# A change to a kernel

A Trainium2 kernel in raw Bass. Each change is traced through the code before it is run; then its result is given, and at the end why.

## The inputs

From the reference program:

~~~python
D_MODEL = 1024
BATCH = 1
SEQ = 512
DEPTH = 1
DEC_BATCH = 8
DEC_SEQ = 1
PAST_LEN = 4096
PAGE_SIZE = 128
FOX_HEADS = 8
FOX_HEAD_DIM = 64
FOX_WIDTH = FOX_HEADS * FOX_HEAD_DIM
Q_BLOCK = 128
FORGET_BIAS_INIT = 3.0
GDN_HEADS = 4
GDN_HEAD_DIM = 128
GDN_WIDTH = GDN_HEADS * GDN_HEAD_DIM
CONV_WIDTH = 4
CONV_CH = 3 * GDN_WIDTH
CHUNK = 64
D_FF = 2816
EPS = 1e-6
SPLIT_SIZES = (FOX_WIDTH, FOX_WIDTH, FOX_WIDTH, FOX_HEADS, CONV_CH, GDN_HEADS, GDN_HEADS, GDN_WIDTH, D_MODEL, D_MODEL)
P_IN = 3 * FOX_WIDTH + FOX_HEADS + CONV_CH + 2 * GDN_HEADS + GDN_WIDTH + 2 * D_MODEL
kernel_name = "fox_gdn_parallel_macaron_step"
~~~

The reference program's inputs, by name, type and shape:

~~~text
x_prompt: float32 [1, 512, 1024]
x_sample: float32 [8, 1, 1024]
cache_k: float32 [1, 320, 128, 8, 64]
cache_v: float32 [1, 320, 128, 8, 64]
cache_logf: float32 [1, 320, 128, 8]
state_gdn: float32 [1, 8, 4, 128, 128]
state_conv: float32 [1, 8, 3, 1536]
page_table: int32 [8, 32]
ffn1_norm_pre: float32 [1, 1024]
ffn1_w_gate: float32 [1, 1024, 2816]
ffn1_w_up: float32 [1, 1024, 2816]
ffn1_w_down: float32 [1, 2816, 1024]
ffn1_norm_post: float32 [1, 1024]
mix_norm_pre: float32 [1, 1024]
w_in: float32 [1, 1024, 5648]
fox_forget_bias: float32 [1, 8]
gdn_conv_w: float32 [1, 4, 1536]
gdn_dt_bias: float32 [1, 4]
gdn_a_log: float32 [1, 4]
gdn_out_norm: float32 [1, 128]
w_branch_fox: float32 [1, 512, 1024]
w_branch_gdn: float32 [1, 512, 1024]
w_out: float32 [1, 1024, 1024]
mix_norm_post: float32 [1, 1024]
ffn2_norm_pre: float32 [1, 1024]
ffn2_w_gate: float32 [1, 1024, 2816]
ffn2_w_up: float32 [1, 1024, 2816]
ffn2_w_down: float32 [1, 2816, 1024]
ffn2_norm_post: float32 [1, 1024]
~~~

## The kernel

This version passes the check below. Parts that the changes do not touch are left out, as marked.

~~~python
from contextlib import ExitStack
import numpy as np
import concourse.bass as bass
from concourse import mybir
F32 = mybir.dt.float32
F32R = mybir.dt.float32r
I32 = mybir.dt.int32
ALU = mybir.AluOpType
ACT = mybir.ActivationFunctionType
AX = mybir.AxisListType
P = 128
D = 1024
KD = D // P
SEQ = 512
NS = 8
T = SEQ + NS
HT = T // 2
FF = 2816
KF = FF // P
NKD = KF // 2
# ... lines 21 to 23 left out
DH = 64
GH = 4
C = 64
# ... lines 27 to 30 left out
V_PRE1, V_POST1, V_PREM, V_POSTM, V_PRE2, V_POST2, V_GDN, V_CONV, V_BIAS, V_ALOG, V_SIGN = (
    0, 8, 16, 24, 32, 40, 48, 49, 97, 98, 99)
NVEC = 100
# ... lines 34 to 37 left out
def program(nc, a):
    ctx = ExitStack()
    with ctx:
        start_of = {}
        def sb(name, shape, dt=F32, scope=ctx):
            start_of[name] = -(-nc.sbuf_base // 32) * 32
            return scope.enter_context(nc.sbuf_tensor(name, shape, dt))
        def over(name, shape, dt, tensor, skip=0):
            return nc.alloc_sbuf_tensor_at(name, shape, dt, offset=start_of[tensor] + 4 * skip)
        def sem(name):
            return ctx.enter_context(nc.semaphore(name))
# ... lines 49 to 51 left out
        vecs = sb("vecs", [P, NVEC])
        w_raw = sb("w_raw", [P, 2, NKD, P])
        w_high = sb("w_high", [P, 2, NKD, P], F32R)
        w_low = sb("w_low", [P, 2, NKD, P], F32R)
        psum = ctx.enter_context(nc.psum_tensor("psum", [P, 8, 512], F32))
        def pair(g):
            return psum[:, 2 * g:2 * g + 2, 0:HT]
        def halves(t):
            return t.rearrange("p (h t) -> p h t", h=2)
        loaded = [sem("block_loaded0"), sem("block_loaded1")]
        high_done = sem("block_high_done")
        low_done = sem("block_low_done")
        block_used = sem("block_used")
        s_in = sem("inputs_loaded")
        x_in = [sem(f"x_loaded{k}") for k in range(KD)]
        s_out = sem("outputs_stored")
        count = {"block": 0, "out": 0, "in": 0}
        def load_block(eng, dram, i, n, u, nk):
            if not isinstance(n, int) or n >= 2:
                eng.wait_ge(low_done, n - 1)
            eng.dma_start(w_raw[:, u, 0:nk, :].rearrange("p k m -> p (k m)"),
                          dram[ds(i), :, :].rearrange("a p k -> p (a k)")).then_inc(loaded[u], 16)
        def load_first(eng, dram, n0, nk):
            for u in range(2):
                load_block(eng, dram, u, n0 + u, u, nk)
        def load_stream(eng, dram, blocks, n0, nk, first=True):
            if first:
                load_first(eng, dram, n0, nk)
            with eng.Fori(1, blocks // 2) as i:
                for u in range(2):
                    load_block(eng, dram, i * 2 + u, i * 2 + (n0 + u), u, nk)
        def split_high(act, n, u, nk, guard=True):
            act.wait_ge(loaded[u], (n - u) * 8 + 16)
            if guard:
                act.wait_ge(block_used, n - 1)
            act.activation(w_high[:, u, 0:nk, :], w_raw[:, u, 0:nk, :], ACT.Copy).then_inc(high_done, 1)
        def split_low(dve, n, u, nk):
            dve.wait_ge(high_done, n + 1)
            dve.tensor_tensor(w_low[:, u, 0:nk, :], w_raw[:, u, 0:nk, :],
                              w_high[:, u, 0:nk, :].bitcast(F32), ALU.subtract).then_inc(low_done, 1)
        def block_products(pe, n, u, ks, banks, high, low, k0, start, stop, done=None,
                           by_chunk=None):
            pe.wait_ge(low_done, n + 1)
            last = ks[-1]
            tok = [slice(h * HT, (h + 1) * HT) for h in range(2)]
            out = [psum[:, 2 * banks + h, 0:HT] for h in range(2)]
            for j, k in enumerate(ks):
                s = start and j == 0
                e = stop and k == last
                if by_chunk is not None:
                    pe.wait_ge(by_chunk[0], by_chunk[1] + k + 1)
                for h in range(2):
                    pe.matmul(out[h], w_high[:, u, k, :], high[:, k0 + j, tok[h]], start=s, stop=False)
                for h in range(2):
                    pe.matmul(out[h], w_high[:, u, k, :], low[:, k0 + j, tok[h]], start=False, stop=False)
                for h in range(2):
                    mm = pe.matmul(out[h], w_low[:, u, k, :], high[:, k0 + j, tok[h]], start=False, stop=e)
            mm.then_inc(done if done is not None else block_used, 1)
        norm_sq = sem("norm_squares")
        norm_sum = sem("norm_sum")
        norm_root = sem("norm_root")
        norm_rec = sem("norm_factor")
        sq = sb("sq", [P, 2, T])
        root = sb("root", [P, T])
        factor = sb("factor", [P, T])
        norms = [0]
        def square(act, src, k, n, u=None):
            u = k % 2 if u is None else u
            if n or not isinstance(k, int) or k >= 2:
# ... lines 121 to 132 stand in the diff
                square(act, x[:, k, :], k, n)
                if k in (2, 4):
                    split_high(act, block_n + k // 4, k // 4, KD)
            factor_act(act, n)
        def square_sum(pe, k, n, u, start=False, stop=False):
            pe.wait_ge(norm_sq, k + (n * KD + 1))
            for h in range(2):
                mm = pe.matmul(psum[:, 6 + h, 0:HT], ones[:, :], sq[:, u, h * HT:(h + 1) * HT],
                               start=start, stop=stop)
            mm.then_inc(norm_sum, 1)
        def norm_pe(pe, n):
            if n:
# ... lines 145 to 152 stand in the diff
        h_low_done = sem("h_low_done")
        hcount = [0]
        def scaled_dve(dve, vcol, h_high, h_low, n, m0):
            dve.wait_ge(norm_rec, n + 1)
            for k in range(KD):
                if k >= 2:
                    dve.wait_ge(h_low_done, m0 + k - 1)
                dve.scalar_tensor_tensor(out=h_f[:, k % 2, :], in0=x[:, k, :], scalar=vecs[:, vcol + k:vcol + k + 1],
                                         in1=factor[:, :], op0=ALU.mult, op1=ALU.mult).then_inc(h_ready, 1)
                if k >= 1:
                    low_of(dve, h_high, h_low, m0, k - 1)
            low_of(dve, h_high, h_low, m0, KD - 1)
        def low_of(dve, h_high, h_low, m0, k):
            dve.wait_ge(h_high_done, m0 + k + 1)
            dve.tensor_tensor(h_low[:, k, :], h_f[:, k % 2, :], h_high[:, k, :].bitcast(F32),
# ... lines 168 to 174 stand in the diff
        x_new = sem("x_updated")
        def residual_dve(dve, y, vcol, weight, n, r0):
            dve.wait_ge(norm_rec, n + 1)
            for k in range(KD):
                if k >= 2:
                    dve.wait_ge(x_new, r0 + k - 1)
                dve.scalar_tensor_tensor(out=res_tmp[:, k % 2, :], in0=y[:, k, :], scalar=vecs[:, vcol + k:vcol + k + 1],
                                         in1=factor[:, :], op0=ALU.mult, op1=ALU.mult).then_inc(res_scaled, 1)
# ... lines 183 to 194 stand in the diff
            m0 = hcount[0]
            f0 = which * KF
            y0 = which * KD
            r0 = norms[0] // 2 * KD
            with ExitStack() as scope:
                h_high = sb(f"h_high{which}", [P, KD, T], F32R, scope)
                h_low = sb(f"h_low{which}", [P, KD, T], F32R, scope)
                a_high = sb(f"a_high{which}", [P, KF, T], F32R, scope)
                a_low = sb(f"a_low{which}", [P, KF, T], F32R, scope)
                sg = sb(f"silu{which}", [P, 2, T], F32, scope)
                af = sb(f"hidden{which}", [P, 2, T], F32, scope)
                y = over(f"y{which}", [P, KD, T], F32, f"h_high{which}")
                block = scope.enter_context(nc.Block())
# ... lines 208 to 219 stand in the diff
                    if store:
                        for k in range(KD):
                            sp.wait_ge(x_new, r0 + k + 1)
                            sp.dma_start(a["o_y"][:, k, :], x[:, k, :]).then_inc(s_out, 16)
                        count["out"] += KD
                        sp.wait_ge(s_out, 16 * count["out"])
                @block.gpsimd
# ... lines 227 to 250 stand in the diff
                                       af[:, u:u + 1, :], ACT.Copy).then_inc(hid_high, 1)
                    def body(m, tail=False):
                        for u in range(2):
                            nk = NKD if tail and u == 1 else KD
                            split_high(act, m * 2 + (n0 + 2 * u + 2), 0, nk)
                            silu(m + u, u)
                            split_high(act, m * 2 + (n0 + 2 * u + 3), 1, nk)
                            high(m + u, u)
                    body(0)
                    with act.Fori(1, KF // 2 - 1) as i:
                        body(i * 2)
                    body(KF - 2, tail=True)
                    def down(m, tail=False):
                        for u in range(2):
# ... lines 265 to 267 left out
                            act.wait_ge(block_used, m * 2 + (nb + 2 * u + 2))
                            if isinstance(m, int):
                                dst = y[:, m + u, :]
                                dst = halves(dst)
                            else:
                                dst = y[:, ds(m + u), :].rearrange("p a (h t) -> p (a h) t", h=2)
                            square(act, pair(u), m + u, norm_n + 1, u)
                            act.activation(dst, pair(u), ACT.Copy).then_inc(y_copied, 1)
                    with act.Fori(0, KD // 2 - 1) as i:
                        down(i * 2)
                    down(KD - 2, tail=True)
                    factor_act(act, norm_n + 1)
                    if which == 0:
                        next_norm_act(act, norm_n + 2, r0, nb + 2 * KD)
                @block.vector
# ... lines 283 to 297 stand in the diff
                                              ALU.mult).then_inc(hid_f, 1)
                            dve.wait_ge(hid_high, m + (f0 + u + 1))
                            mm = m + u
                            at = slice(mm, mm + 1) if isinstance(mm, int) else ds(mm)
                            dve.tensor_tensor(a_low[:, at, :], af[:, u:u + 1, :], a_high[:, at, :].bitcast(F32),
                                              ALU.subtract).then_inc(hid_low, 1)
                    body(0)
                    with dve.Fori(1, KF // 2 - 1) as i:
                        body(i * 2)
                    body(KF - 2, tail=True)
                    def down(m, tail=False):
                        for u in range(2):
                            if not (tail and u == 1):
                                split_low(dve, m * 2 + (nb + 2 * u + 2), 0, NKD)
                                split_low(dve, m * 2 + (nb + 2 * u + 3), 1, NKD)
                    with dve.Fori(0, KD // 2 - 1) as i:
                        down(i * 2)
                    down(KD - 2, tail=True)
                    dve.wait_ge(y_copied, y0 + KD)
                    residual_dve(dve, y, v_post, 0.5, norm_n + 1, r0)
                    if which == 0:
                        split_low(dve, nb + 2 * KD, 0, KD)
                        split_low(dve, nb + 2 * KD + 1, 1, KD)
# ... lines 321 to 338 stand in the diff
                    def down(m, first=False):
                        for u in range(2):
                            if not first:
                                pe.wait_ge(y_copied, m + (y0 + u - 1))
                            block_products(pe, m * 2 + (nb + 2 * u), 0, range(NKD), u, a_high, a_low, 0, True, False)
                            block_products(pe, m * 2 + (nb + 2 * u + 1), 1, range(NKD), u, a_high, a_low, NKD, False, True)
                            if not (first and u == 0):
                                square_sum(pe, m + (u - 1), norm_n + 1, 1 - u, start=first)
                    down(0, first=True)
                    with pe.Fori(1, KD // 2) as i:
                        down(i * 2)
                    square_sum(pe, KD - 1, norm_n + 1, 1, stop=True)
# ... lines 351 to 355 left out
        def mixer():
            mix = ctx.enter_context(ExitStack())
            proj = sb("proj", [P, SLOTS, T], F32, mix)
            rows = sb("rows", [96, T], F32, mix)
            cum = sb("cum", [96, SEQ], F32, mix)
            onew = sb("gdn_new", [P, GH * NS], F32, mix)
            start_of["branch"] = -(-nc.sbuf_base // 32) * 32
            h_high = sb("mix_h_high", [P, KD, T], F32R, mix)
            h_low = sb("mix_h_low", [P, KD, T], F32R, mix)
            fox_o = (over("fox_high", [P, 4, T], F32R, "branch"), over("fox_low", [P, 4, T], F32R, "branch", 4 * T))
            gdn_o = (over("gdn_high", [P, 4, T], F32R, "branch", 8 * T), over("gdn_low", [P, 4, T], F32R, "branch", 12 * T))
            x_back = sem("x_reloaded")
# ... lines 368 to 375 stand in the diff
            NB = NPROJ + 16
            R, J = 2, 4
            NG = PAGES // 4
            NQ = SEQ // P
            NI = GH * NS
# ... lines 381 to 511 left out
            with ExitStack() as scope:
# ... lines 513 to 662 left out
                def _(pool):
# ... lines 664 to 676 left out
                    def keep(n):
                        pool.wait_ge(lin_out, n + 1)
                        pool.dma_start(a["spill"][n - Z0, :, :], spill[:, n % 2, :]).then_inc(spilled[n % 2], 16)
                    pool.wait_ge(idx_done, 1)
                    for n in range(8):
                        if n:
# ... lines 683 to 689 stand in the diff
                    pool.wait_ge(small_dve, 8)
                    pool.dma_start(a["o_logf"], rows[0:HEADS, :]).then_inc(stored, 16)
                    pool.wait_ge(stored, 16)
                    pool.memset(cr[:, :].bitcast(F32), 0.0).then_inc(cr_zero, 1)
                    pool.wait_ge(tails, 9)
                    pool.dma_start(a["o_tail"], tail[:, :, :]).then_inc(stored, 16)
# ... lines 696 to 712 left out
                    pool.wait_ge(block_used, n0 + NB)
# ... lines 714 to 744 left out
                def _(act):
                    scaled_act(act, h_high, m0)
                    act.wait_ge(small_in, 32)
                    act.activation(w16_high[:, :, :], w16[:, :, :], ACT.Copy).then_inc(small_act, 1)
                    def block_out(n):
# ... lines 750 to 752 left out
                        act.wait_ge(block_used, n0 + n + 1)
                        if n < Z0:
                            if n == 10:
                                act.wait_ge(small_dve, 8)
                            act.activation(halves(proj[:, slot_of(n), :]), pair(u), ACT.Copy).then_inc(lin_out, 1)
                        else:
# ... lines 759 to 761 left out
                            act.activation(halves(spill[:, u, :]), pair(u), func).then_inc(lin_out, 1)
                    def small_steps():
                        act.wait_ge(small_dve, 3)
                        act.activation(wl[:, :], wl[:, :], ACT.Exp).then_inc(small_act, 1)
                        act.activation(coef[:, :], vecs[0:96, V_ALOG:V_ALOG + 1], ACT.Exp).then_inc(small_act, 1)
                        act.activation(wb[64:96, :], wz[64:96, :], ACT.Exp, scale=-1.0).then_inc(small_act, 1)
                        act.wait_ge(small_act, 2)
                        act.activation(wl[:, :], wl[:, :], ACT.Ln, bias=1.0).then_inc(small_act, 1)
                    def conv_silu(c):
                        act.wait_ge(cs, 4 * c + 4)
                        act.activation(cv[:, c, 0:SEQ], cv[:, c, 0:SEQ], ACT.Silu).then_inc(silu_done, 1)
# ... lines 773 to 780 left out
                    def length_factor(half):
                        act.wait_ge(l_root, 4 * half + 4)
                        act.activation(lb[:, :, :], lb[:, :, :], ACT.Exp, scale=-0.5).then_inc(l_exp, 1)
# ... lines 784 to 791 left out
                    def prob_copy(r, g):
                        act.wait_ge(pt_pe, NG * r + g + 1)
                        act.activation(sc[:, g * 512:(g + 1) * 512], psum[:, 3 if r else 4 + g % 2, :], ACT.Copy).then_inc(pt_act, 1)
                    for n in range(NB):
# ... lines 796 to 800 left out
                        if n == 9:
                            act.wait_ge(fin, 32)
                            act.activation(sel[:, :, :], sel_raw[:, :, :], ACT.Copy)
                            act.activation(causal[:, :], causal_raw[:, :], ACT.Copy).then_inc(sel_done, 1)
# ... lines 805 to 827 left out
                        if n == 17:
# ... lines 829 to 831 left out
                            act.activation(cv[:, :, new], cnew[:, :, :], ACT.Silu).then_inc(silu_done, 1)
# ... lines 833 to 836 left out
                        if n == 20:
# ... lines 838 to 841 left out
                            act.activation(ssr[:, :, :], ssr[:, :, :], ACT.Exp, scale=-0.5).then_inc(sl_root, 1)
                            act.wait_ge(small_dve, 8)
                            act.activation(erow[32:64, :], rows[32:64, new], ACT.Exp).then_inc(decay_new, 1)
# ... lines 845 to 857 left out
                    act.activation(ident_r[:, :], ident[:, :], ACT.Copy).then_inc(ident_done, 1)
                    act.wait_ge(gb_zero, 1)
                    act.activation(gbr[32:36, 0, :], cum[32:36, :], ACT.Copy)
                    act.activation(gbr[64:68, 1, :], cum[64:68, :], ACT.Copy).then_inc(parts_high, 1)
                    act.wait_ge(levels_in, 32)
                    act.activation(mask_r[:, :], mask[:, :], ACT.Copy).then_inc(parts_high, 1)
                    for u in range(2):
                        act.wait_ge(spilled[u], 16 * (NB - Z0) // 2)
                    def gdn_step(kind, i):
                        if kind == "spread":
# ... lines 868 to 870 left out
                            act.activation(eg[:, :], psum[:, 5, :], ACT.Exp).then_inc(p_act, 1)
# ... lines 872 to 877 left out
                            act.activation(el[:, :], el[:, :], ACT.Exp).then_inc(p_act, 1)
                        elif kind == "turn":
                            for n, dst in enumerate((vbt, kbt, kht)):
                                act.wait_ge(p_turn, 3 * i + n + 1)
                                act.activation(dst[:, i, :], psum[:, (7, 5, 6)[n], :], ACT.Copy).then_inc(p_tok, 1)
                        elif kind == "inverse":
                            act.wait_ge(l_pe, i + 1)
                            act.activation(dm[:, i, :], psum[:, 5 + i % 3, :], ACT.Copy).then_inc(l_act, 1)
                        elif kind == "level" and i < HL:
# ... lines 887 to 889 left out
                            act.activation(tmp[:, i % GH, :], psum[:, 5, :], ACT.Copy).then_inc(l_act, 1)
                        elif kind == "solve":
                            act.wait_ge(w_pe, HL + i + 1)
                            act.activation(vbt[:, i, :], psum[:, 6, :], ACT.Copy).then_inc(w_act, 1)
                            act.activation(dm[:, i, :], psum[:, 7, :], ACT.Copy).then_inc(w_act, 1)
                        elif kind == "update" and i % 2:
                            p = i // 2
                            act.wait_ge(c_out, p + 1)
                            act.activation(cv[:, 0:GH, p * P:(p + 1) * P], psum[:, 7, :].rearrange("p (h k) -> p h k", h=GH),
                                           ACT.Copy).then_inc(c_copy, 1)
                    def exp(t):
# ... lines 901 to 904 left out
                        act.activation(prb[:, t % 2, 0:S], psum[:, t % 2, 0:S], ACT.Exp, bias=stat[:, t, 0:1],
                                       scale=DH ** -0.5, accum_out=stat[:, t, 1:2]).then_inc(f_exp, 1)
                    def turned(t):
# ... lines 908 to 911 left out
                        act.activation(prt[:, t % 2, 0:S], psum[:, t % 2, 0:S], ACT.Copy).then_inc(ft_copy, 1)
                    def out(c):
                        act.wait_ge(fo_turn, c + 1)
                        act.activation(fox_high[:, c, 0:SEQ], psum[:, 2, :], ACT.Copy).then_inc(fo_high, 1)
                    def gated_log(h, n):
                        act.wait_ge(z_sum, n + 1)
                        act.activation(inv4[:, h, 0:SEQ], psum[:, 5 + h % 2, :], ACT.Ln, bias=eps_col[:, 0:1],
                                       scale=1.0 / P).then_inc(z_root, 1)
                    for t in range(N + 2):
# ... lines 921 to 938 left out
                        if t == N - 1:
# ... lines 940 to 946 left out
                            act.activation(inv4[:, :, new], by_head(psum[:, 7, 0:NI]), ACT.Ln, bias=eps_col[:, 0:1],
                                           scale=1.0 / P).then_inc(z_root, 1)
                        if t == N:
# ... lines 950 to 952 left out
                            for h in (0, 2):
                                act.activation(inv4[:, h:h + 2, :], inv4[:, h:h + 2, :], ACT.Exp, scale=-0.5).then_inc(z_inv, 1)
                        if t == N + 1:
                            act.wait_ge(so_copy, R)
                            act.activation(fox_high[:, :, SEQ:T], so[:, :, :], ACT.Copy).then_inc(so_copy, 1)
                            for h in range(GH):
                                act.wait_ge(z_dve, h + 1)
                                act.activation(gdn_high[:, h, :], cv[:, h, :], ACT.Copy).then_inc(z_high, 1)
                    out(3)
                @block.vector
                def _(dve):
                    scaled_dve(dve, V_PREM, h_high, h_low, norm_n, m0)
                    dve.wait_ge(ptb_loaded, 16 * 9)
                    for r in range(R):
                        dve.scalar_tensor_tensor(out=idx[:, r, :], in0=ptb[:, r, :], scalar=float(HEADS),
                                                 in1=hrow[:, :].broadcast_to([P, PAGES]), op0=ALU.mult,
                                                 op1=ALU.add).then_inc(idx_done, 1)
                    dve.wait_ge(small_act, 1)
                    dve.tensor_tensor(w16_low[:, :, :], w16[:, :, :], w16_high[:, :, :].bitcast(F32),
                                      ALU.subtract).then_inc(small_dve, 1)
# ... lines 973 to 975 left out
                    dve.wait_ge(h_low_done, m0 + KD)
                    dve.tensor_scalar(halves(wz[:, :]), psum[0:96, 4:6, 0:HT], vecs[0:96, V_BIAS:V_BIAS + 1],
                                      vecs[0:96, V_SIGN:V_SIGN + 1], ALU.add, ALU.mult).then_inc(small_dve, 1)
# ... lines 979 to 984 left out
                    dve.scalar_tensor_tensor(out=wsum[:, :], in0=wz[:, :], scalar=0.0, in1=wl[:, :],
                                             op0=ALU.max, op1=ALU.add).then_inc(small_dve, 1)
                    dve.tensor_scalar(wb[64:96, :], wb[64:96, :], 1.0, None, ALU.add).then_inc(small_dve, 1)
# ... lines 988 to 993 left out
                    dve.tensor_tensor_scan(cum[:, :], starts[:, :], rows[:, 0:SEQ], 0.0, ALU.mult,
                                           ALU.add).then_inc(small_dve, 1)
# ... lines 996 to 1007 left out
                    def forgets(r):
# ... lines 1009 to 1014 left out
                        dve.tensor_tensor_scan(sc[:, 0:PAGES * P], ones[:, 0:1].broadcast_to([P, PAGES * P]),
                                               sc[:, 0:PAGES * P], 0.0, ALU.mult, ALU.add).then_inc(scan_dve, 1)
                    def forget_parts():
# ... lines 1018 to 1020 left out
                        dve.scalar_tensor_tensor(out=cr[32:40, :], in0=cum[0:8, :], scalar=-DH ** 0.5,
                                                 in1=cr[0:8, :].bitcast(F32), op0=ALU.mult,
                                                 op1=ALU.subtract).then_inc(cr_low, 1)
                    def take_scores(r, g):
# ... lines 1025 to 1027 left out
                        dve.scalar_tensor_tensor(out=sc[:, at], in0=psum[:, key_bank[r][g], :], scalar=DH ** -0.5,
                                                 in1=sc[:, at], op0=ALU.mult, op1=ALU.add).then_inc(sc_dve, 1)
# ... lines 1030 to 1037 left out
                    def peak_scores(r):
                        nb = (NG + 2) * r + NG
                        dve.wait_ge(nbias, nb)
                        dve.tensor_reduce(st[:, r, NM:NM + 1], st[:, r, MX:MX + NG], AX.X, ALU.max).then_inc(nbias, 1)
                        dve.wait_ge(nbias, nb + 1)
# ... lines 1043 to 1054 left out
                    def probs_sum(r):
                        dve.wait_ge(p_exp, (NG + 1) * (r + 1))
                        dve.tensor_reduce(st[:, r, RI:RI + 1], st[:, r, RS:RS + NG], AX.X, ALU.add).then_inc(p_sum, 1)
                        dve.wait_ge(p_sum, 3 * r + 1)
                        dve.tensor_tensor(st[:, r, RI:RI + 1], st[:, r, RI:RI + 1], st[:, r, PN:PN + 1],
                                          ALU.add).then_inc(p_sum, 1)
                        dve.wait_ge(p_sum, 3 * r + 2)
                        dve.reciprocal(st[:, r, RI:RI + 1], st[:, r, RI:RI + 1]).then_inc(p_sum, 1)
                    def masked(r):
# ... lines 1064 to 1070 left out
                        dve.tensor_tensor(om_r[:, :], om_r[:, :], psum[:, 4 if r else 6, :], ALU.add).then_inc(om_done, 1)
# ... lines 1072 to 1079 left out
                    def conv(c):
# ... lines 1081 to 1089 left out
                        for d in range(1, 4):
                            dve.wait_ge(cs, 4 * c + d)
                            dve.scalar_tensor_tensor(out=dst[:, d:SEQ], in0=src[:, 0:SEQ - d], scalar=w[:, 3 - d:4 - d],
                                                     in1=dst[:, d:SEQ], op0=ALU.mult, op1=ALU.add).then_inc(cs, 1)
                    def conv_new():
# ... lines 1095 to 1101 left out
                        for i in range(3):
# ... lines 1103 to 1106 left out
                            dve.tensor_tensor(cnew[:, :, :], cnew[:, :, :], tap[:, :, :], ALU.add).then_inc(c_new, 1)
# ... lines 1108 to 1265 left out
                    def low(c):
# ... lines 1267 to 1362 left out
                    for h in range(GH):
                        dve.wait_ge(z_high, h + 1)
                        dve.tensor_tensor(gdn_low[:, h, :], cv[:, h, :], gdn_high[:, h, :].bitcast(F32),
                                          ALU.subtract).then_inc(z_low, 1)
                    low(3)
                @block.tensor
                def _(pe):
                    def products(n):
# ... lines 1371 to 1373 left out
                        block_products(pe, n + n0, u, range(KD), u, h_high, h_low, 0, True, True,
                                       by_chunk=(h_low_done, m0) if n == 0 else None)
                    def small_products():
                        pe.wait_ge(small_dve, 1)
                        for h in range(2):
                            tok = slice(h * HT, (h + 1) * HT)
# ... lines 1380 to 1601 left out
                    def gdn_step(kind, i):
# ... lines 1603 to 1671 left out
                        elif kind == "state":
                            p, r = i // 2, C * (i % 2)
                            tok = slice(i * C, (i + 1) * C)
# ... lines 1675 to 1741 left out
        def merge(fox_o, gdn_o, x_back):
            n0 = count["block"]
            nb = n0 + KD
            norm_n = norms[0]
            r0 = KD
# ... lines 1747 to 1752 left out
            with ExitStack() as scope:
# ... lines 1754 to 1760 left out
                def _(sp):
                    for m in range(2, KD):
                        load_block(sp, a["w_merge"], m, n0 + m, m % 2, KD)
                    sp.dma_start(x[:, :, :], a["x_spill"]).then_inc(x_back, 16)
# ... lines 1765 to 1773 left out
                @block.scalar
                def _(act):
                    split_high(act, n0, 0, KD)
                    split_high(act, n0 + 1, 1, KD)
                    for m in range(KD):
                        split_high(act, n0 + 2 + m, m % 2, KD)
# ... lines 1780 to 1792 stand in the diff
                    split_low(dve, n0 + 1, 1, KD)
                    for m in range(KD):
                        split_low(dve, n0 + 2 + m, m % 2, KD)
                        dve.wait_ge(g_in[m % 2], 32 * (m // 2 + 1))
                        dve.wait_ge(fox_used, m + 1)
                        if m >= 2:
                            dve.wait_ge(m_low, m - 1)
                        dve.tensor_tensor(halves(mf[:, m % 2, 0, :]), halves(gt[:, m % 2, 0, :]), pair(2 * (m % 2)),
                                          ALU.mult).then_inc(m_dve, 1)
                        dve.wait_ge(block_used, n0 + m + 1)
                        dve.tensor_tensor(halves(mf[:, m % 2, 1, :]), halves(gt[:, m % 2, 1, :]), pair(2 * (m % 2) + 1),
                                          ALU.mult).then_inc(m_dve, 1)
                        dve.wait_ge(m_dve, 3 * m + 2)
                        dve.tensor_tensor(mf[:, m % 2, 0, :], mf[:, m % 2, 0, :], mf[:, m % 2, 1, :],
                                          ALU.add).then_inc(m_dve, 1)
# ... lines 1808 to 1820 stand in the diff
                        if m >= 2:
                            pe.wait_ge(m_dve, 3 * (m - 2) + 2)
                        b = 2 * (m % 2)
                        block_products(pe, n0 + m, m % 2, range(0, 4), b, *fox_o, 0, True, True, fox_used)
                        block_products(pe, n0 + m, m % 2, range(4, 8), b + 1, *gdn_o, 0, True, True)
                    pe.wait_ge(m_dve, 3 * (KD - 2) + 2)
                    for m in range(KD):
                        if m >= 2:
                            pe.wait_ge(y_out, m - 1)
                        block_products(pe, nb + m, m % 2, range(KD), m % 2, mg_high, mg_low, 0, True, True,
                                       by_chunk=(m_low, 0) if m == 0 else None)
# ... lines 1832 to 1843 stand in the diff
        "w_branch_gdn", "w_out", "mix_norm_post", "ffn2_norm_pre", "ffn2_w_gate", "ffn2_w_up", "ffn2_w_down",
        "ffn2_norm_post"]
def blocks_of(w, nk):
    k, m = w.shape
    w = w.reshape(k // (P * nk), nk, P, m // P, P).transpose(3, 0, 2, 1, 4)
    return np.ascontiguousarray(w.reshape(-1, P, nk * P))
# ... lines 1850 to 1853 left out
def layout(i):
# ... lines 1855 to 1905 left out
    at, tok = np.arange(P)[:, None], np.arange(SEQ)
# ... lines 1907 to 1937 left out
~~~

## The check

Each version is built for the chip and then run in the instruction-level simulator with its race detector on. The run must end, and the outputs must be finite and agree with the reference within bounds. A version can fail by a data race, a semaphore race, a deadlock, NaN or inf, wrong values, a read of memory that it has not written, or a refusal by the build. The simulator fills memory that was never written with NaN and refuses most reads of bytes that still belong to an earlier tile.

## Change 1, to the kernel above

~~~diff
--- before.py
+++ after.py
@@ -121,12 +121,33 @@
                 act.wait_ge(norm_sum, k + (n * KD - 1))
             dst = sq[:, u, :] if src.shape[1] != 2 else halves(sq[:, u, :])
             act.activation(dst, src, ACT.Square).then_inc(norm_sq, 1)
-        def factor_act(act, n, width=D):
+        def factor_act(act, n):
             act.wait_ge(norm_sum, (n + 1) * KD)
             act.activation(halves(root[:, :]), psum[:, 6:8, 0:HT], ACT.Ln, bias=eps_col[:, 0:1],
-                           scale=1.0 / width).then_inc(norm_root, 1)
+                           scale=1.0 / D).then_inc(norm_root, 1)
             act.wait_ge(norm_root, n + 1)
-            act.activation(factor[:, :], root[:, :], ACT.Exp, scale=-0.5).then_inc(norm_rec, 1)
+            act.activation(halves(factor[:, :]), halves(root[:, :]), ACT.Exp, scale=-0.5).then_inc(norm_rec, 1)
+        def weighted_act(act, h_high, vcol, m0, n, r0, block_n):
+            for k in range(KD):
+                if r0 is None:
+                    act.wait_ge(x_in[k], 16)
+                    if k == 0:
+                        act.wait_ge(vecs_in, 16)
+                        split_high(act, block_n, 0, KD, guard=False)
+                else:
+                    if k == 0:
+                        split_high(act, block_n + 1, 1, KD)
+                    act.wait_ge(x_new, r0 + k + 1)
+                act.activation(h_high[:, k, :], x[:, k, :], ACT.Copy, scale=vecs[:, vcol + k:vcol + k + 1]
+                               ).then_inc(h_high_done, 1)
+                square(act, x[:, k, :], k, n)
+                if r0 is None and k == 0:
+                    split_high(act, block_n + 1, 1, KD, guard=False)
+        def weighted_low(dve, h_high, h_low, vcol, m0, k):
+            dve.wait_ge(h_high_done, m0 + k + 1)
+            dve.scalar_tensor_tensor(out=h_low[:, k, :], in0=x[:, k, :], scalar=vecs[:, vcol + k:vcol + k + 1],
+                                     in1=h_high[:, k, :].bitcast(F32), op0=ALU.mult,
+                                     op1=ALU.subtract).then_inc(h_low_done, 1)
         def next_norm_act(act, n, r0, block_n):
             for k in range(KD):
                 act.wait_ge(x_new, r0 + k + 1)
@@ -145,8 +166,30 @@
                 pe.wait_ge(norm_root, n)
             for k in range(KD):
                 square_sum(pe, k, n, k % 2, k == 0, k == KD - 1)
+        def first_products(pe, n, high, low, m0, norm_n):
+            if norm_n:
+                pe.wait_ge(norm_root, norm_n)
+            tok = [slice(h * HT, (h + 1) * HT) for h in range(2)]
+            for k in range(KD):
+                pe.wait_ge(h_low_done, m0 + k + 1)
+                for u in range(2):
+                    if k == 0:
+                        pe.wait_ge(low_done, n + u + 1)
+                    for h in range(2):
+                        pe.matmul(psum[:, 2 * u + h, 0:HT], w_high[:, u, k, :], high[:, k, tok[h]], start=k == 0, stop=False)
+                    for h in range(2):
+                        pe.matmul(psum[:, 2 * u + h, 0:HT], w_high[:, u, k, :], low[:, k, tok[h]], start=False, stop=False)
+                    for h in range(2):
+                        mm = pe.matmul(psum[:, 2 * u + h, 0:HT], w_low[:, u, k, :], high[:, k, tok[h]], start=False,
+                                       stop=k == KD - 1)
+                    if u == 0:
+                        if k == KD - 1:
+                            mm.then_inc(block_used, 1)
+                        square_sum(pe, k, norm_n, k % 2, k == 0, k == KD - 1)
+            mm.then_inc(block_used, 1)
         eps_col = sb("eps_col", [P, 1])
         s_eps = sem("eps_set")
+        vecs_in = sem("vecs_loaded")
         h_f = sb("h_f", [P, 2, T])
         h_ready = sem("h_ready")
         h_high_done = sem("h_high_done")
@@ -168,7 +211,7 @@
                               ALU.subtract).then_inc(h_low_done, 1)
         def scaled_act(act, h_high, m0):
             for k in range(KD):
-                act.wait_ge(h_ready, m0 + k + 1)
+                act.wait_ge(h_ready, k + 1)
                 act.activation(h_high[:, k, :], h_f[:, k % 2, :], ACT.Copy).then_inc(h_high_done, 1)
         res_tmp = h_f
         res_scaled = sem("residual_scaled")
@@ -183,12 +226,25 @@
                 dve.wait_ge(res_scaled, r0 + k + 1)
                 dve.scalar_tensor_tensor(out=x[:, k, :], in0=res_tmp[:, k % 2, :], scalar=weight, in1=x[:, k, :],
                                          op0=ALU.mult, op1=ALU.add).then_inc(x_new, 1)
+        def residual_scaled(dve, y, vcol, n, r0, k):
+            if k == 0:
+                dve.wait_ge(norm_rec, n + 1)
+            if k >= 2:
+                dve.wait_ge(x_new, r0 + k - 1)
+            dve.scalar_tensor_tensor(out=res_tmp[:, k % 2, :], in0=y[:, k, :], scalar=vecs[:, vcol + k:vcol + k + 1],
+                                     in1=factor[:, :], op0=ALU.mult, op1=ALU.mult).then_inc(res_scaled, 1)
+        def residual_pool(pool, r0):
+            for k in range(KD):
+                pool.wait_ge(res_scaled, r0 + k + 1)
+                pool.tensor_tensor(x[:, k, :], x[:, k, :], res_tmp[:, k % 2, :], ALU.add).then_inc(x_new, 1)
+        gate_scaled = sem("gate_scaled")
         gate_silu = sem("gate_silu_done")
+        gate_late = sem("gate_late_factor")
         hid_f = sem("hidden_done")
         hid_high = sem("hidden_high_done")
         hid_low = sem("hidden_low_done")
         y_copied = sem("y_copied")
-        def ffn(which, w_gu, w_dn, v_pre, v_post, store):
+        def ffn(which, w_gu, w_dn, v_pre, v_post, store, mixed=None):
             n0 = count["block"]
             nb = n0 + 2 * KF
             norm_n = norms[0]
@@ -208,12 +264,14 @@
                 @block.sync
                 def _(sp):
                     if which == 0:
+                        sp.dma_start(vecs[:, :], a["vecs"]).then_inc(vecs_in, 16)
+                        sp.dma_start(x[:, 0, :], a["x"][:, 0, :]).then_inc(x_in[0], 16)
+                        load_first(sp, w_gu, n0, KD)
                         sp.dma_start(ones[:, :], a["ones"]).then_inc(s_in, 16)
-                        for k in range(KD):
+                        for k in range(1, KD):
                             sp.dma_start(x[:, k, :], a["x"][:, k, :]).then_inc(x_in[k], 16)
                         sp.dma_start(ident[:, :], a["ident"]).then_inc(s_in, 16)
-                        sp.dma_start(vecs[:, :], a["vecs"]).then_inc(s_in, 16)
-                    load_stream(sp, w_gu, 2 * KF, n0, KD, first=which == 0)
+                    load_stream(sp, w_gu, 2 * KF, n0, KD, first=False)
                     load_stream(sp, w_dn, 2 * KD, nb, NKD)
                     if which == 0:
                         load_first(sp, a["w_proj"], nb + 2 * KD, KD)
@@ -227,24 +285,23 @@
                 def _(pool):
                     if which == 0:
                         pool.memset(eps_col[:, :], EPS).then_inc(s_eps, 1)
+                    else:
+                        residual_pool(pool, r0 - KD)
+                    def late(m, u):
+                        pool.wait_ge(gate_silu, m + (f0 + 1))
+                        pool.tensor_tensor(sg[:, u, :], sg[:, u, :], factor[:, :], ALU.mult).then_inc(gate_late, 1)
+                    with pool.Fori(0, KF // 2) as i:
+                        for u in range(2):
+                            late(i * 2 + u, u)
                 @block.scalar
                 def _(act):
                     if which == 0:
                         act.wait_ge(s_eps, 1)
-                    if which == 0:
-                        for k in range(KD):
-                            act.wait_ge(x_in[k], 16)
-                            square(act, x[:, k, :], k, norm_n)
-                        factor_act(act, norm_n)
-                    if which == 0:
-                        split_high(act, n0, 0, KD, guard=False)
-                        split_high(act, n0 + 1, 1, KD, guard=False)
-                    scaled_act(act, h_high, m0)
+                    weighted_act(act, h_high, v_pre, m0, norm_n, None if which == 0 else r0 - KD, n0)
+                    factor_act(act, norm_n)
                     def silu(m, u):
-                        act.wait_ge(block_used, m * 2 + (n0 + 1))
-                        if not isinstance(m, int) or m >= 2:
-                            act.wait_ge(hid_f, m + (f0 - 1))
-                        act.activation(halves(sg[:, u, :]), pair(0), ACT.Silu).then_inc(gate_silu, 1)
+                        act.wait_ge(gate_scaled, m + (f0 + 1))
+                        act.activation(sg[:, u, :], sg[:, u, :], ACT.Silu).then_inc(gate_silu, 1)
                     def high(m, u):
                         act.wait_ge(hid_f, m + (f0 + 1))
                         act.activation(a_high[:, ds(m) if not isinstance(m, int) else slice(m, m + 1), :],
@@ -283,15 +340,33 @@
                 def _(dve):
                     if which == 0:
                         split_low(dve, n0, 0, KD)
-                        split_low(dve, n0 + 1, 1, KD)
-                    scaled_dve(dve, v_pre, h_high, h_low, norm_n, m0)
+                        for k in range(KD):
+                            weighted_low(dve, h_high, h_low, v_pre, m0, k)
+                            if k == 0:
+                                split_low(dve, n0 + 1, 1, KD)
+                    else:
+                        for k in range(KD):
+                            residual_scaled(dve, mixed, V_POSTM, norm_n - 1, r0 - KD, k)
+                            if k == 1:
+                                split_low(dve, n0 + 1, 1, KD)
+                            if k >= 2:
+                                weighted_low(dve, h_high, h_low, v_pre, m0, k - 2)
+                        for k in (KD - 2, KD - 1):
+                            weighted_low(dve, h_high, h_low, v_pre, m0, k)
                     def body(m, tail=False):
                         for u in range(2):
                             nk = NKD if tail and u == 1 else KD
+                            if isinstance(m, int) and m == 0 and u == 0:
+                                dve.wait_ge(norm_rec, norm_n + 1)
+                            dve.wait_ge(block_used, m * 2 + (n0 + 2 * u + 1))
+                            if not isinstance(m, int) or m >= 2:
+                                dve.wait_ge(hid_f, m + (f0 + u - 1))
+                            dve.tensor_tensor(halves(sg[:, u, :]), pair(0), halves(factor[:, :]),
+                                              ALU.mult).then_inc(gate_scaled, 1)
                             split_low(dve, m * 2 + (n0 + 2 * u + 2), 0, nk)
                             split_low(dve, m * 2 + (n0 + 2 * u + 3), 1, nk)
                             dve.wait_ge(block_used, m * 2 + (n0 + 2 * u + 2))
-                            dve.wait_ge(gate_silu, m + (f0 + u + 1))
+                            dve.wait_ge(gate_late, m + (f0 + u + 1))
                             if not isinstance(m, int) or m >= 2:
                                 dve.wait_ge(hid_low, m + (f0 + u - 1))
                             dve.tensor_tensor(halves(af[:, u, :]), halves(sg[:, u, :]), pair(1),
@@ -321,18 +396,13 @@
                     dve.wait_ge(x_new, r0 + KD)
                 @block.tensor
                 def _(pe):
-                    pe.wait_ge(s_in, 48)
-                    if which == 0:
-                        norm_pe(pe, norm_n)
+                    pe.wait_ge(s_in, 32)
                     def body(m):
-                        if not isinstance(m, int) or m >= 1:
-                            pe.wait_ge(gate_silu, m + f0)
-                        block_products(pe, m * 2 + n0, 0, range(KD), 0, h_high, h_low, 0, True, True,
-                                       by_chunk=(h_low_done, m0) if isinstance(m, int) else None)
-                        if not isinstance(m, int) or m >= 1:
-                            pe.wait_ge(hid_f, m + f0)
+                        pe.wait_ge(gate_scaled, m + f0)
+                        block_products(pe, m * 2 + n0, 0, range(KD), 0, h_high, h_low, 0, True, True)
+                        pe.wait_ge(hid_f, m + f0)
                         block_products(pe, m * 2 + (n0 + 1), 1, range(KD), 1, h_high, h_low, 0, True, True)
-                    body(0)
+                    first_products(pe, n0, h_high, h_low, m0, norm_n)
                     with pe.Fori(1, KF) as m:
                         body(m)
                     pe.wait_ge(hid_low, f0 + KF)
@@ -368,8 +438,9 @@
             zt = over("silu_z", [P, GH, T], F32, "w_low")
             z_in = sem("z_loaded")
             core(proj, rows, cum, h_high, h_low, fox_o, gdn_o, onew, zt, z_in)
-            merge(fox_o, gdn_o, x_back)
+            mixed = merge(fox_o, gdn_o, x_back)
             mix.close()
+            return mixed
         def core(proj, rows, cum, h_high, h_low, fox_o, gdn_o, onew, zt, z_in):
             n0 = count["block"]
             norm_n, m0 = norms[0], hcount[0]
@@ -683,7 +754,7 @@
                             pool.wait_ge(block_used, n0 + n)
                         for t in range(4 * n, 4 * n + 4):
                             gather(0, t)
-                    pool.wait_ge(h_ready, m0 + KD)
+                    pool.wait_ge(h_ready, KD)
                     pool.dma_start(a["x_spill"], x[:, :, :]).then_inc(x_out, 16)
                     pool.wait_ge(x_out, 16)
                     pool.dma_start(s0[:, :, :], a["state_in"]).then_inc(s_state, 16)
@@ -1780,13 +1851,12 @@
                         act.wait_ge(m_dve, 3 * m + 3)
                         act.activation(mg_high[:, m, :], mf[:, m % 2, 0, :], ACT.Copy).then_inc(m_high, 1)
                     for m in range(KD):
-                        if m < KD - 2:
+                        if m < KD - 1:
                             split_high(act, nb + 2 + m, m % 2, KD)
                         act.wait_ge(block_used, nb + m + 1)
                         square(act, pair(m % 2), m, norm_n)
                         act.activation(halves(y[:, m, :]), pair(m % 2), ACT.Copy).then_inc(y_out, 1)
                     factor_act(act, norm_n)
-                    next_norm_act(act, norm_n + 1, r0, nb + KD)
                 @block.vector
                 def _(dve):
                     split_low(dve, n0, 0, KD)
@@ -1808,13 +1878,10 @@
                         dve.wait_ge(m_high, m + 1)
                         dve.tensor_tensor(mg_low[:, m, :], mf[:, m % 2, 0, :], mg_high[:, m, :].bitcast(F32),
                                           ALU.subtract).then_inc(m_low, 1)
-                    for m in range(KD - 2):
+                    for m in range(KD - 1):
                         split_low(dve, nb + 2 + m, m % 2, KD)
                     dve.wait_ge(y_out, KD)
                     dve.wait_ge(x_back, 16)
-                    residual_dve(dve, y, V_POSTM, 1.0, norm_n, r0)
-                    split_low(dve, nb + KD, 0, KD)
-                    split_low(dve, nb + KD + 1, 1, KD)
                 @block.tensor
                 def _(pe):
                     for m in range(KD):
@@ -1832,12 +1899,12 @@
                         if m:
                             square_sum(pe, m - 1, norm_n, (m - 1) % 2, start=(m == 1))
                     square_sum(pe, KD - 1, norm_n, 1, stop=True)
-                    norm_pe(pe, norm_n + 1)
             count["block"] = nb + KD
             norms[0] += 1
+            return y
         ffn(0, a["w_gu1"], a["w_dn1"], V_PRE1, V_POST1, False)
-        mixer()
-        ffn(1, a["w_gu2"], a["w_dn2"], V_PRE2, V_POST2, True)
+        mixed = mixer()
+        ffn(1, a["w_gu2"], a["w_dn2"], V_PRE2, V_POST2, True, mixed)
 _INS = ["x_prompt", "x_sample", "cache_k", "cache_v", "cache_logf", "state_gdn", "state_conv", "page_table",
         "ffn1_norm_pre", "ffn1_w_gate", "ffn1_w_up", "ffn1_w_down", "ffn1_norm_post", "mix_norm_pre", "w_in",
         "fox_forget_bias", "gdn_conv_w", "gdn_dt_bias", "gdn_a_log", "gdn_out_norm", "w_branch_fox",
~~~

### Trace

1. The hunks in order.
- `factor_act`: drops `width`; the Exp now goes through `halves` views of `factor` and `root`.
- New `weighted_act` and `weighted_low`: write `h_high` and `h_low` straight from `x` times a vector column; semaphores `h_high_done`, `h_low_done`, `norm_sq`, `x_in`, `vecs_in`, `x_new`.
- New `first_products`: blocks 0 and 1 interleaved over k, banks 0 to 3, square sums in banks 6 and 7.
- New semaphore `vecs_in`. `scaled_act` waits `h_ready` at `k + 1`.
- New `residual_scaled` (DVE) and `residual_pool` (Pool): `res_tmp`, `x`, `res_scaled`, `x_new`.
- New semaphores `gate_scaled`, `gate_late`; `ffn` takes `mixed`.
- ffn sync: load order changed, `s_in` now totals 32, `load_first` for which 0 is issued early.
- ffn Pool: `residual_pool` and the `late` loop. ffn scalar: `weighted_act`, `factor_act`, in-place silu. ffn vector: weighted lows, gate scaling. ffn tensor: `first_products`, new waits.
- `mixer` and `merge` return `y`; core's Pool waits `h_ready` at `KD`; merge extends its splits to m = 6 and drops its residual, next norm and `norm_pe`; `norms[0] += 1`.

2. Name clash. Is `residual_scaled` also a variable? The semaphore's Python name is `res_scaled`; "residual_scaled" is only its string. No clash.

3. Factor algebra. The gate must be silu(f·g)·(f·u). `gate_scaled` writes sg = pair(0)·factor, ACT applies Silu, Pool multiplies by factor, and DVE multiplies by pair(1). That equals silu(f·g)·f·u, so the values agree. Pool touches only `sg` and `factor`, both in SBUF.

4. Startup for which 0. SP loads vecs, x[0], blocks 0 and 1. `load_block` waits only for n >= 2. ACT waits `x_in[0]` and `vecs_in`, then `split_high(act, 0, 0)` waits loaded[0] >= 16. It then writes h_high[0], squares k=0, and splits block 1. DVE: `split_low` 0, `weighted_low` 0, `split_low` 1. DVE reads x[k] and vecs after `h_high_done`, an increment of an ACT instruction that followed those waits. ACT k=2's square waits `norm_sum >= 1`, which PE gives after h_low 0 and low 0. No cycle: block 1's splits precede it on ACT and DVE.

5. PE `first_products`, which 0. It waits `s_in` 32 (ones and ident). k=0 waits h_low_done >= 1 and low_done >= 1, then >= 2 for u=1. Each u opens banks 2u and 2u+1, so the starts are in different banks. Square sums start on banks 6, 7 at k=0. block_used becomes 1 at k=7, u=0, then 2 at the end. `square_sum(k)` waits norm_sq >= k+1, and norm_sum reaches 8. `factor_act` waits 8, root, then norm_rec = 1. ACT issues nothing it waits upon afterwards. Closed.

6. ACT/DVE/PE body(0), which 0. SP `load_stream(first=False)`: does block 2 get loaded? The Fori from 1 loads n=2 after low_done >= 1 and n=3 after >= 2. ACT `split_high(2)` waits block_used >= 1, and the DVE gate scale waits block_used >= 1 and norm_rec >= 1. ACT silu(0) waits gate_scaled >= 1. DVE split_low 2 needs high_done >= 3, which ACT issued before silu. ACT split_high(3) waits block_used >= 2, available from first_products. DVE then waits gate_late >= 1, which needs silu and Pool. hid_f 1; ACT `high` is called within body (left in context, after split 3). PE body(1) waits gate_scaled >= 1, block_products waits low_done >= 3, then hid_f >= 1 before bank 2/3. Bank 0/1 is free once gate_scaled read it. No cycle.

7. `sg` reuse, m=2, slot 0. DVE writes sg[0] after `hid_f >= m+f0+u-1` = 1, its own earlier reader of sg[0]; Pool's late 0 completed before that hid_f. ACT's silu 2 waits gate_scaled >= 3, and Pool's late 2 gate_silu >= 3. Loop trip m=2, u=1: hid_f >= 2. Last trip m=20, u=1: hid_f >= 20, which is unit 19. Good. Pool's Fori runs 0..10, units 0..21, total 22 = KF. For which 1, f0=22 offsets match.

8. `factor` lifetime. Pool and DVE read factor until unit 21. The next write is `factor_act(norm_n+1)`, which waits norm_sum for the down phase; those PE products wait `hid_low >= f0+KF`, after all Pool lates. Closed.

9. `h_f` and `h_ready`. The mixer is now the only `scaled_dve` user, so h_ready runs 1..8 and `k+1` matches; Pool's wait `KD` matches. h_high_done still carries m0: ffn 0 adds 8, mixer 8, ffn 1 8, and `hcount` advances in unprinted lines.

10. Merge splits. `range(KD-1)` at m=6 handles split nb+8, slot 0: the first ffn block. On ACT it waits loaded[0] for nb+8, and block_used >= nb+7, given by block nb+6. ACT at m=6 reaches it before waiting block_used nb+7, so the wait is on PE's product 6, which needs low_done for nb+6 and y_out >= 5; all earlier. DVE likewise. SP's loading in merge of the ffn blocks was used by the old `split_low(dve, nb + KD)`, so the load exists in that block (lines left out). Block nb+9, slot 1, is split in ffn: ACT `split_high(n0+1, 1)` at k=0 waits block_used >= n0, i.e. all merge blocks; loaded[1] expects (n-1)·8+16. DVE splits it at k == 1, before weighted_low 0. ffn's SP loop begins with block n0+2, waiting low_done >= n0+1, fine.

11. Norm indices. Merge: norm_n = N, norms += 1. ffn 1 norm_n = N+1. Norm counts were 2 per ffn, 1 mixer: ffn 0 uses 0, 1; mixer 2; merge 3 by the old +1... `r0 = norms[0] // 2 * KD`: at ffn 1 the old norms[0] was 4 or 5. ffn 0's end previously computed the mixer's pre norm in `next_norm_act(norm_n + 2)`, i.e. 2; merge norm is 3, ffn 1's pre norm 4, its post 5. r0 = 4//2·8 = 16, matching x_new after ffn 0 (8) and the mix residual (16). With `norms[0] += 1` merge leaves 4, provided it enters at 3; that holds since merge squares `norm_n` directly after norm 2. So r0-KD = 8 in ffn 1.

12. Mix residual in ffn 1. DVE `residual_scaled` waits norm_rec >= norm_n-1+1 = 4, merge's factor. It writes res_tmp[k%2] and, for k >= 2, waits x_new >= 8+k-1. Pool waits res_scaled >= 8+k+1 and adds into x. ACT weighted waits x_new >= 8+k+1. DVE weighted_low(k-2) waits h_high_done. ACT's square k=2 waits norm_sum >= 4·8+1 from PE, which needs h_low_done for k=0; DVE issues weighted_low 0 after residual_scaled 2, which needs x_new 9 only. ACT square 3 needs h_low 1, after residual 3. The chain advances. PE k=0,u=1 needs block n0+1's low, issued at k=1. `factor` is rewritten by ACT after norm_sum 40, which needs h_low 7, after every residual_scaled on DVE. Fine.

13. Is `mixed` memory alive in ffn 1? `y` was returned from merge, whose scope closes, and `mix.close()` frees proj and rows. ffn 1 then allocates h_high1, h_low1, a_high1, a_low1, silu1, hidden1 from the same base. ffn 1 sizes: h 2×16640 bytes, a 2×45760, sg and af 4160 each, 133120 bytes in all. `y`'s definition is among lines 1747 to 1760, left out. The question is whether `weighted_act` writing h_high[:, 0] at k=0 overwrites mixed[:, k>=1] that DVE still reads. ACT's h_high[k] write waits x_new for k, and DVE's residual_scaled(k+1) may be unissued. If `y` sat in the h_high region the race would be certain. The first-half offsets hold proj; a base in a_high's range would be untouched until PE's gate phase, when `high` writes. The deliberate handing of the handle suggests such placement, but no printed line gives it.

14. PSUM banks across first_products in ffn 1. `pe.wait_ge(norm_root, norm_n)` guards banks 6, 7 against the merge factor read. Banks 0 to 3: merge outputs were read before y_out 8, in the earlier Block. PE's body waits `gate_scaled >= m+f0`; m=1 for which 1 gives 23, unit 22 of the global count. Good. In ffn 1, `s_in` 32 was already met. For ffn 0, could vecs be read by mixer engines before loading? All follow vecs_in consumers.

15. Same-engine and legality. `activation` with scale a [P,1] pointer and Copy into F32R: scale pointers are allowed. h_high = round(x·w), and h_low = x·w − h_high; a rounding difference is tiny. Squares of x use slots k%2 with the norm_sum guard. ACT reading its own `root` waits norm_root. Mixer's `scaled_dve` reads x after ffn 0's residual with a final x_new wait. Pool add of x reads the DMA-reloaded x: DVE waits x_back 16 at merge, and the Block boundary follows. ffn 1's x_new is bumped by Pool 8 times, then by DVE in the final residual at r0=16. Are those ordered? PE's down phase needs factor, thus all 24-8 increments were seen: ACT waited for x_new 16. Similarly res_scaled at 16.

16. Weighing: waits and counts close everywhere printed. The riskiest access is DVE's read of `mixed` from merge's closed scope against ACT's early h_high1 writes, which rests on an omitted placement. The gate chain is closed by `dve.wait_ge(gate_late, m + (f0 + u + 1))`. The forecast is a pass, with a data race on `mixed` as the alternative.

Verdict before the run: it passes the check (chance of passing: 66 in 100).

### Result

The version passed the check. It also gave the right result on a Trainium2 chip.

## Why change 1 passed

A near version deadlocked:

~~~text
DeadlockException: Deadlock detected!
simulate(): machine quiescent with 61 timeline(s) still parked — deadlock:
  core 0 I-1666: parked on SemWait { wait: SyncWait { sync_type: semaphore, id: 103, ant_name: Some("block_low_done"), wait_mode: sem_ge_imm, wait_value: Some(63), wait_reg: None }, receive_overhead_ns: 0 }
  core 0 I-2554: parked on SemWait { wait: SyncWait { sync_type: semaphore, id: 151, ant_name: Some("page_rows_ready"), wait_mode: sem_ge_imm, wait_value: Some(1), wait_reg: None }, receive_overhead_ns: 8 }
[cut]
~~~

From that version to this one:

~~~diff
--- before.py
+++ after.py
@@ -212,5 +212,5 @@
         def scaled_act(act, h_high, m0):
             for k in range(KD):
-                act.wait_ge(h_ready, m0 + k + 1)
+                act.wait_ge(h_ready, k + 1)
                 act.activation(h_high[:, k, :], h_f[:, k % 2, :], ACT.Copy).then_inc(h_high_done, 1)
         res_tmp = h_f
@@ -755,5 +755,5 @@
                         for t in range(4 * n, 4 * n + 4):
                             gather(0, t)
-                    pool.wait_ge(h_ready, m0 + KD)
+                    pool.wait_ge(h_ready, KD)
                     pool.dma_start(a["x_spill"], x[:, :, :]).then_inc(x_out, 16)
                     pool.wait_ge(x_out, 16)
~~~

`h_ready` is incremented only in `scaled_dve`. The change removes the ffn's calls to `scaled_dve` and `scaled_act`, so the mixer's eight increments become the first. The mixer's `m0` is `hcount[0]`. Its update is not printed, but after the first ffn it must be 8 to match `h_high_done`, which `weighted_act` still raises eight times.

The near version kept `act.wait_ge(h_ready, m0 + k + 1)`, which asks for 9 at k = 0. DVE issues two scaled products, so `h_ready` reaches 2. It then parks in `low_of` on `h_high_done` 9, which only the waiting ACT can raise. Neither reaches the mixer's later splits.

The message fits: 60 blocks precede the mixer, and the two splits that end the first ffn's DVE block bring `low_done` to 62. The parked wait for 63 on `block_low_done` is likely the sync queue's load of block 64. `page_rows_ready` is likely downstream, since DVE builds `idx` after `scaled_dve`.

`act.wait_ge(h_ready, k + 1)` counts from the real total of zero, and `pool.wait_ge(h_ready, KD)` does the same for the spill of `x`. The other handshakes keep `m0` because their producers still run in the ffn. The rule comes from the code: a threshold must be reachable by the increments that remain.

The trace in hindsight. The forecast was right. Step 9 decided it: the mixer is the only remaining user, so `h_ready` runs 1 to 8. It did not say that `m0` would have deadlocked, and step 16 ranked another access as riskiest.

Step 13 is false where it says "the race would be certain". If `y` began exactly where `h_high` begins, writing `h_high[:, k, :]` would wait for `x_new` of k, which Pool raises after `res_scaled` of k, hence after DVE read `mixed[:, k, :]`. That order is closed.

Step 13 also guessed the placement of `y`, and steps 9, 10 and 11 relied on left-out lines for `hcount`, the loads and the norm counts. The pass settles the doubt over `mixed` for the simulator only. The chip run gave the right result, which shows no race but does not exclude one.

To carry over. When a change removes some users of a semaphore that runs through several phases, recount its total at each remaining wait. Offsets shared with another semaphore, here `m0`, stay valid only for the one whose increments are all kept.
